# Differential attention layer followed by a grouped top-two mixture of experts

A Trainium2 kernel in raw Bass, and a series of changes to it. Each change is traced through the code, then its result is given.

`project` normalises and projects the tokens, `attend` runs differential attention, `mix_and_route` applies the output projection and the router, `run_experts` runs the experts and `finish` the last norm; each is a block of per-engine programs ordered only by semaphores. In `attend` a schedule `slots[n]` lets scoring run ahead of turning by `LEAD` cost units, one unit being 128 columns of a row. PE scores pieces into `ps_s`, VectorE moves them into `p0_ring` and `p1_ring`, ScalarE exponentiates them, and gpsimd scales the `p1` row by `coef` and adds it to the `p0` row, counting `scaled` and `mixed`. PE then transposes `p0` blocks into `ps_t` for the product with V, and `out` multiplies the result by the reciprocals in `inv`. Ring space is reused once `take` has waited for `turned` (`p0_ring`) and `mixed` (`p1_ring`).

## The inputs

The reference program's inputs, by name, type and shape:

~~~text
x: float32 [1, 2048, 1024]
rel_bias_table: float32 [32, 8]
norm_mix: float32 [1, 1024]
norm_ffn: float32 [1, 1024]
norm_final: float32 [1024]
diff_w_in: float32 [1, 1024, 3072]
diff_lambda_qk: float32 [1, 4, 64]
diff_subln: float32 [1, 128]
diff_w_out: float32 [1, 1024, 1024]
ret_w_in: float32 [0, 1024, 6144]
ret_w_out: float32 [0, 2048, 1024]
moe_w_group: float32 [1, 1024, 4]
moe_b_group: float32 [1, 4]
moe_w_expert: float32 [1, 1024, 32]
moe_b_expert: float32 [1, 32]
moe_w_gate: float32 [1, 32, 1024, 512]
moe_w_up: float32 [1, 32, 1024, 512]
moe_w_down: float32 [1, 32, 512, 1024]
~~~

## The kernel

This version passes the check below. Parts that the changes do not touch are left out, as marked.

~~~python
from contextlib import ExitStack
import concourse.bass as bass
from concourse import mybir
F32 = mybir.dt.float32
F32R = mybir.dt.float32r
I32 = mybir.dt.int32
U32 = mybir.dt.uint32
ALU = mybir.AluOpType
ACT = mybir.ActivationFunctionType
AX = mybir.AxisListType
P = 128
SEQ = 2048
D = 1024
TILES = SEQ // P
KC = D // P
HEADS = 8
HALF = 64
NEG = -1e30
LOWEST = -3e38
LAMBDA_INIT = 0.8 - 0.6
POOL_NOT = 20
def gate(eng, sem, value, passed):
    eng.wait_ge(sem, value)
    eng.sem_inc(passed, 1)
FIRST_QUAD = 2
# ... lines 26 to 31 left out
def project(nc, io, keep, scratch, sem):
    GROUPS = SEQ // 512
    WB = 256
    QKB = 2 * D // WB
    VB = D // WB
    BLOCKS = QKB + VB
    x_rows = io["x"].rearrange("o (t p) d -> (o t) p d", p=P)
    w_rows = io["diff_w_in"].rearrange("o (c p) n -> p (o c) n", p=P)
    with ExitStack() as ctx:
        def sb(name, shape, dt=F32):
            return ctx.enter_context(nc.sbuf_tensor(name, shape, dt))
# ... lines 43 to 57 left out
        ps = ctx.enter_context(nc.psum_tensor("ps1", [P, 8, 512], F32))
# ... lines 59 to 71 left out
        BANKS = 8
        MEASURED = 6
        TURNED0, HN_LO0, NORMED0, INVERTED0, SQUARED0 = 4, 2, 1, 1, 1
        QK_FILLS = QKB * BANKS
        V_FILLS = VB * TILES
# ... lines 77 to 128 left out
        def _(pool):
            pool.memset(ident[:, :], 1.0).then_inc(ident_set, 1)
            pool.wait_ge(ident_set, 1)
            pool.affine_select(out=ident[:, :], in_=ident[:, :], compare_op=ALU.is_equal, fill=0.0, base=0,
                               pattern=[[-1, P]], channel_multiplier=1).then_inc(ident_set, 1)
            pool.memset(eps[:, :], 1e-6).then_inc(eps_set, 1)
            pool.memset(flip[:, :], 1.0).then_inc(flip_set, 1)
            pool.wait_ge(flip_set, 1)
            pool.affine_select(out=flip[:, :], in_=flip[:, :], compare_op=ALU.is_equal, fill=0.0, base=-(P - 1),
                               pattern=[[1, P]], channel_multiplier=1).then_inc(flip_set, 1)
            with pool.Fori(0, BLOCKS) as b:
                gate(pool, w_split, b + 1, passed)
                pool.dma_start(w_raw[:, :, :], w_rows[:, :, bass.ds(b * WB, WB)]).then_inc(w_in, 16)
        @block.scalar
        def _(act):
            act.sem_inc(squared, 1)
            act.wait_ge(eps_set, 1)
            def measure(t):
                g, i = t // 4, t % 4
                act.wait_ge(x_in[g % 2 * 2 + i // 2], g // 2 * 32 + 32)
                act.wait_ge(squared, t + SQUARED0)
                nc.scalar.activation(ps[:, 6:8, :].rearrange("p a b -> p (a b)"), x_tile(g, i), ACT.Square,
                                     accum_out=sumsq[:, g % 2, i:i + 1]).then_inc(squared, 1)
                if i == 3:
                    act.wait_ge(squared, t + 1 + SQUARED0)
                    if g >= 2:
                        act.wait_ge(inverted, g - 1 + INVERTED0)
                    nc.scalar.activation(root[:, g % 2, :], sumsq[:, g % 2, :], ACT.Sqrt, bias=eps[:, 0:1],
                                         scale=1.0 / D).then_inc(rooted, 1)
            for t in range(MEASURED):
                measure(t)
            for t in range(TILES):
                act.wait_ge(turned, t + 1 + TURNED0)
                nc.scalar.activation(hnT_hi[:, :, t * P:(t + 1) * P], turned_tile(t), ACT.Copy).then_inc(hn_hi, 1)
                if t + MEASURED < TILES:
                    measure(t + MEASURED)
            def take(fill, n, slot_uses, dst, src):
                act.wait_ge(filled, fill + 1)
                act.wait_ge(stored[n % 4], slot_uses + 1)
                nc.scalar.activation(dst, src, ACT.Copy).then_inc(out_hi, 1)
            with act.Fori(0, QKB) as b:
                for n in range(8):
                    take(b * 8 + n + 1, n, b * 32 + 16 * (n // 4), stage[:, n % 4, 0:512], ps[:, n, :])
            act.wait_ge(out_lo, BANKS + QK_FILLS)
            with act.Fori(0, VB) as b:
                for n in range(TILES):
                    act.wait_ge(filled, b * TILES + (QK_FILLS + n + 2))
                    act.wait_ge(stored[n % 4], b * 64 + (QKB * 32 + 16 * (n // 4) + 1))
                    nc.scalar.activation(stage[:, n % 4, 0:WB].bitcast(F32), ps[:, n % 8, 0:WB], ACT.Copy).then_inc(out_lo, 1)
        @block.vector
        def _(dve):
# ... lines 180 to 186 left out
            nc.vector.tensor_scalar(z[:, 0:2 * P], ps[0:HEADS, 5, 0:2 * P], z0[:, 0:1], HALF ** 0.5,
                                    ALU.subtract, ALU.mult).then_inc(z_set, 1)
            dve.wait_ge(z_set, 2)
            nc.vector.memset(z[:, 2 * P:3 * P], NEG).then_inc(z_set, 1)
            dve.wait_ge(g_in, 16)
            def scale(t):
                g, i = t // 4, t % 4
                if i == 0:
                    dve.wait_ge(rooted, g + 1)
                    if g >= 2:
                        dve.wait_ge(normed, (g - 1) * 4 + NORMED0)
                    nc.vector.reciprocal(rstd[:, g % 2, :], root[:, g % 2, :]).then_inc(inverted, 1)
                    dve.wait_ge(inverted, g + 1 + INVERTED0)
                nc.vector.scalar_tensor_tensor(out=x_tile(g, i), in0=x_tile(g, i), scalar=rstd[:, g % 2, i:i + 1],
                                               in1=g_row[:, :], op0=ALU.mult, op1=ALU.mult).then_inc(normed, 1)
            def split(b, slot, freed=None):
                dve.wait_ge(w_in, b * 16 + 16)
                if freed is not None:
                    dve.wait_ge(filled, freed + 1)
                nc.vector.tensor_copy(w_hi[:, slot], w_raw[:, :, :]).then_inc(w_hi_set, 1)
                dve.wait_ge(w_hi_set, b + 1)
# ... lines 208 to 233 left out
        def _(pe):
# ... lines 235 to 239 left out
            for t in range(TILES):
# ... lines 241 to 245 left out
                for c in range(KC):
                    mm = pe.transpose(ps[:, (t % 3) * 2 + c // 4, (c % 4) * P:(c % 4 + 1) * P],
                                      x_tile(t // 4, t % 4)[:, c * P:(c + 1) * P], ident[:, :])
                mm.then_inc(turned, 1)
            TERMS = ((w_lo, hnT_hi), (w_hi, hnT_lo), (w_hi, hnT_hi))
            pe.wait_ge(tab_in, 48)
# ... lines 252 to 254 left out
            for k in range(4):
                mm = pe.matmul(ps[:, (2, 3, 6, 7)[k], :], flip[:, :], skewed[:, k * 512:(k + 1) * 512], start=True, stop=True)
            mm.then_inc(flipped, 1)
            pe.wait_ge(hn_lo, TILES + 2)
            with pe.Fori(0, QKB // 2) as b2:
                for half in range(2):
                    pe.wait_ge(w_split, b2 * 2 + (half + 2))
                    for n in range(8):
# ... lines 263 to 266 left out
                        for w, h in TERMS:
                            for c in range(KC):
                                mm = pe.matmul(ps[:, n, :], w[:, half, c, (n // 4) * P:(n // 4 + 1) * P],
                                               h[:, c, (n % 4) * 512:(n % 4 + 1) * 512], start=k == 0, stop=k == 23)
                                k += 1
                        mm.then_inc(filled, 1)
            with pe.Fori(0, VB // 2) as b2:
                for half in range(2):
                    pe.wait_ge(w_split, b2 * 2 + (QKB + half + 2))
                    for n in range(TILES):
                        pe.wait_ge(out_lo, b2 * (2 * TILES) + (QK_FILLS + half * TILES + n + 1))
                        k = 0
                        for w, h in TERMS:
                            for c in range(KC):
                                mm = pe.matmul(ps[:, n % 8, 0:WB], h[:, c, n * P:(n + 1) * P], w[:, half, c, :],
                                               start=k == 0, stop=k == 23)
                                k += 1
                        mm.then_inc(filled, 1)
def attend(nc, io, keep, scratch, sem):
    SCALE = HALF ** -0.5
    NEAR = 2 * P
    WIDE = 1024
    QUADS = (FIRST_QUAD, 0, 3, 1)
    LEAD = 72
    P0, P1 = 70 * 256, 24 * 256
    A_RING, V_LAG = 4, 2
    quads = [(h, j) for h in range(HEADS) for j in QUADS]
    rows = [(g, 4 * j + a) for g, (h, j) in enumerate(quads) for a in range(4)]
    pieces = []
    for r, (g, i) in enumerate(rows):
        w = (i + 1) * P
# ... lines 298 to 301 left out
    units = [(g, k) for g, (h, j) in enumerate(quads) for k in range(4 * j + 4)]
    NG, NR, NC, NU = len(quads), len(rows), len(pieces), len(units)
    first_piece = [min(c for c in range(NC) if pieces[c][0] == r) for r in range(NR)]
    last_piece = [max(c for c in range(NC) if pieces[c][0] == r) for r in range(NR)]
    first_unit = [min(u for u in range(NU) if units[u][0] == g) for g in range(NG)]
    last_unit = [max(u for u in range(NU) if units[u][0] == g) for g in range(NG)]
    def tiles(u):
        g, k = units[u]
        return 4 - max(0, k - 4 * quads[g][1])
    BEGIN, END = -LEAD // 4, NU + 8
    slots, c, scored_cost, turned_cost = {}, 0, 0.0, 4 * BEGIN
    for n in range(BEGIN, END):
        start = c
        while c < NC and scored_cost < turned_cost + LEAD:
            scored_cost += pieces[c][3] / (2 * P)
            c += 1
        slots[n] = range(start, c)
        turned_cost += tiles(n) if 0 <= n < NU else 4
    slot_of = {c: n for n, cs in slots.items() for c in cs}
    def ring(capacity):
# ... lines 322 to 355 left out
    with ExitStack() as ctx:
        def sb(name, shape, dt=F32):
            return ctx.enter_context(nc.sbuf_tensor(name, shape, dt))
        k_st = (keep["k0"], sb("k_st", [P, 2, SEQ], F32R))
        v_st = sb("v_st", [P, 2, TILES, P])
        p0_ring = sb("p0_ring", [P, P0])
        p1_ring = keep["p1_ring"]
        aT = sb("aT", [P, A_RING, 512])
        oT = sb("oT", [P, 512])
        o_sb = sb("o_sb", [P, 2, 4, P])
        sb("gap", [P, 3072])
        sb("q_first_place", [P, 2, 2, 512], F32R)
        q_st = (keep["q_first"], sb("q_second", [P, 2, 2, 512], F32R))
        sb("near_place", [P, 2, NEAR])
        near = keep["near_both"]
        top = sb("top", [P, 4, 2, 3])
        shift = sb("shift", [P, 8, 2])
        sums = sb("sums", [P, 8, 2])
        inv = sb("inv", [P, 16, 2])
        coef = sb("coef", [P, 8, 1])
        lq = sb("lq", [P, 4, HALF])
        dots = sb("dots", [P, 2])
        nil = sb("nil", [P, D // 4])
        edots = sb("edots", [P, 2])
        neg_lam = sb("neg_lam", [P, 1])
        ps_s = ctx.enter_context(nc.psum_tensor("ps_s", [P, 2, WIDE], F32))
        ps_t = ctx.enter_context(nc.psum_tensor("ps_t", [P, 2, 512], F32))
        ps_o = ctx.enter_context(nc.psum_tensor("ps_o", [P, 2, 512], F32))
# ... lines 384 to 394 left out
        block = ctx.enter_context(nc.Block())
        def p0(r, k0, k1):
            return p0_ring[:, p0_at[r] + k0:p0_at[r] + k1]
        def p1(r, k0, k1):
            return p1_ring[:, p1_at[r] + k0:p1_at[r] + k1]
        def load_k(eng, h):
# ... lines 401 to 411 left out
        def _(sp):
# ... lines 413 to 423 left out
            for n in range(BEGIN, END):
# ... lines 425 to 436 left out
                for g in range(NG):
                    if last_unit[g] + V_LAG + 4 == n:
                        h, j = quads[g]
                        gate(sp, o_set, g + 1, passed)
                        sp.dma_start(scratch["o"][j * 512:(j + 1) * 512, h * P:(h + 1) * P].rearrange("(a p) e -> p a e", a=4),
                                     o_sb[:, g % 2]).then_inc(o_out[g % 2], 16)
                if n == NU:
                    gate(sp, mixed, NR, passed)
                    sp.dma_start(keep["wo_raw"], io["diff_w_out"].rearrange("o (c p) n -> p (o c) n", p=P)
                                 [:, 0:KC // 2]).then_inc(wo_in, 16)
            sp.wait_ge(nil_out, 32)
            for k in range(2):
                sp.wait_ge(o_out[k], 16 * NG // 2)
        @block.gpsimd
        def _(pool):
            pool.memset(nil[:, :], 0.0).then_inc(nil_set, 1)
            for r, (g, i) in enumerate(rows):
                w = (i + 1) * P
                pool.wait_ge(coefed, r + 1)
                pool.tensor_scalar(p1(r, 0, w), p1(r, 0, w), coef[:, r % 8, :], 0.0, ALU.mult, ALU.add).then_inc(scaled, 1)
                pool.wait_ge(scaled, r + 1)
                pool.tensor_tensor(p0(r, 0, w), p0(r, 0, w), p1(r, 0, w), ALU.add).then_inc(mixed, 1)
        @block.scalar
        def _(act):
            act.wait_ge(dotted, 2)
            nc.scalar.activation(edots[:, :], dots[:, :], ACT.Exp).then_inc(lam_set, 1)
            for n in range(BEGIN, END):
                if 0 <= n < NU:
                    a0 = 4 - tiles(n)
                    act.wait_ge(turned, turn_of["T", n] + 1)
                    if n >= A_RING:
                        act.wait_ge(summed, n - A_RING + 1)
                    nc.scalar.activation(aT[:, n % A_RING, a0 * P:], ps_t[:, turn_of["T", n] % 2, a0 * P:],
                                         ACT.Copy).then_inc(t_out, 1)
                for g in range(NG):
                    if last_unit[g] + V_LAG == n:
                        act.wait_ge(summed, last_unit[g] + 1)
                        if g:
                            act.wait_ge(turned, turn_of["U", g - 1] + 1)
                        nc.scalar.activation(oT[:, :], ps_o[:, g % 2, :], ACT.Copy).then_inc(oT_set, 1)
                for r, m in exps[n]:
                    act.wait_ge(peaked, r + 1)
                    p = (p0, p1)[m](r, 0, (rows[r][1] + 1) * P)
                    nc.scalar.activation(p, p, ACT.Exp, bias=shift[:, r % 8, m:m + 1],
                                         accum_out=sums[:, r % 8, m:m + 1]).then_inc(raised, 1)
        @block.vector
        def _(dve):
            dve.wait_ge(lq_in, 16)
            for k in range(2):
                nc.vector.tensor_tensor_reduce(lq[:, 2 * k, :], lq[:, 2 * k, :], lq[:, 2 * k + 1, :], 1.0, 0.0,
                                               ALU.mult, ALU.add, dots[:, k:k + 1]).then_inc(dotted, 1)
            def set_lambda():
                dve.wait_ge(lam_set, 1)
                nc.vector.scalar_tensor_tensor(out=neg_lam[:, :], in0=edots[:, 1:2], scalar=LAMBDA_INIT,
                                               in1=edots[:, 0:1], op0=ALU.subtract, op1=ALU.subtract).then_inc(lam_set, 1)
                dve.wait_ge(lam_set, 2)
            def take(c):
# ... lines 494 to 499 left out
                if c == first_piece[r]:
                    if r % 16 == 0:
                        dve.wait_ge(k_in[h % 2], 48 * (h // 2 + 1))
                    if p0_frees[r] >= 0:
                        dve.wait_ge(turned, turn_of["T", last_unit[rows[p0_frees[r]][0]]] + 1)
                    if p1_frees[r] >= 0:
                        dve.wait_ge(mixed, p1_frees[r] + 1)
                p = (p0, p1)[m]
                dve.wait_ge(scored, c + 1)
                if far:
                    col = 0 if not last else 1
                    ins = nc.vector.tensor_scalar(p(r, k0, k0 + far), ps_s[:, c % 2, 0:far], SCALE, None,
                                                  ALU.mult, ALU.max, accum_out=top[:, r % 4, m, col:col + 1])
# ... lines 513 to 523 left out
                nc.vector.tensor_reduce(shift[:, r % 8, :], top[:, r % 4, :, first:3], AX.X, ALU.max,
                                        negate=True).then_inc(peaked, 1)
            def weigh(r):
                if r == 0:
                    set_lambda()
                dve.wait_ge(raised, 2 * r + 2)
                nc.vector.reciprocal(inv[:, r % 16, :], sums[:, r % 8, :]).then_inc(inverted, 1)
                if r >= 8:
                    dve.wait_ge(scaled, r - 7)
                dve.wait_ge(inverted, r + 1)
                nc.vector.scalar_tensor_tensor(out=coef[:, r % 8, :], in0=sums[:, r % 8, 0:1], scalar=neg_lam[:, 0:1],
                                               in1=inv[:, r % 16, 1:2], op0=ALU.mult, op1=ALU.mult).then_inc(coefed, 1)
            def out(g):
                t = turn_of["U", g]
                dve.wait_ge(turned, t + 1)
                if g >= 2:
                    dve.wait_ge(o_out[g % 2], 16 * (g // 2))
                r = 4 * g % 16
                nc.vector.tensor_tensor(o_sb[:, g % 2], ps_t[:, t % 2, :].rearrange("p (a e) -> p a e", a=4),
                                        inv[:, r:r + 4, 0:1].to_broadcast([P, 4, P]), ALU.mult).then_inc(o_set, 1)
            for n in range(BEGIN, END):
                for c in slots[n]:
                    take(c)
                    if c == last_piece[pieces[c][0]]:
# ... lines 548 to 554 left out
        def _(pe):
            def score(c):
# ... lines 557 to 567 left out
                for j in range(0, n, 512):
                    e = min(512, n - j)
                    for hl in (1, 0):
                        mm = pe.matmul(ps_s[:, c % 2, j:j + e], q_st[g % 2][:, hl, m, a * P:(a + 1) * P],
                                       k_st[h % 2][:, m, k0 + j:k0 + j + e], start=hl == 1, stop=hl == 0)
                mm.then_inc(scored, 1)
            def ps_t_free(t):
                if t >= 2:
                    kind, x = turns[t - 2]
                    if kind == "T":
                        pe.wait_ge(t_out, x + 1)
                    else:
                        pe.wait_ge(o_set, x + 1)
            def turn(u):
                g, k = units[u]
                t = turn_of["T", u]
                if u == first_unit[g]:
                    pe.wait_ge(mixed, 4 * g + 4)
                ps_t_free(t)
                for a in range(4 - tiles(u), 4):
                    mm = pe.transpose(ps_t[:, t % 2, a * P:(a + 1) * P], p0(4 * g + a, k * P, (k + 1) * P), ident[:, :])
                mm.then_inc(turned, 1)
            def add_v(u):
                g, k = units[u]
# ... lines 592 to 602 left out
            def turn_back(g):
# ... lines 604 to 606 left out
                for a in range(4):
                    mm = pe.transpose(ps_t[:, t % 2, a * P:(a + 1) * P], oT[:, a * P:(a + 1) * P], ident[:, :])
                mm.then_inc(turned, 1)
            for n in range(BEGIN, END):
                for c in slots[n]:
# ... lines 612 to 619 left out
EXPERTS = 32
GROUPS_E = 4
PER_GROUP = EXPERTS // GROUPS_E
FF = 512
FC = FF // P
ROUTES = GROUPS_E + EXPERTS
SLOTS = EXPERTS * SEQ + P
BLOCKS_MAX = 2 * SEQ // P + EXPERTS
COLS = 8
GS, DS = 4, 2
GC, DC = KC // GS, FC // DS
# ... lines 631 to 636 left out
def mix_and_route(nc, io, keep, scratch, sem):
    with ExitStack() as ctx:
        def sb(name, shape, dt=F32):
            return ctx.enter_context(nc.sbuf_tensor(name, shape, dt))
# ... lines 641 to 687 left out
        ps_a = ctx.enter_context(nc.psum_tensor("ps_a", [P, D], F32))
        ps_b = ctx.enter_context(nc.psum_tensor("ps_b", [P, D], F32))
        ps_c = ctx.enter_context(nc.psum_tensor("ps_c", [P, D], F32))
        ps_d = ctx.enter_context(nc.psum_tensor("ps_d", [P, 512], F32))
        ps_e = ctx.enter_context(nc.psum_tensor("ps_e", [P, 512], F32))
# ... lines 693 to 714 left out
        DEEP = 5
# ... lines 716 to 728 left out
        def has(at, lag):
            return 0 <= at - lag < TILES
# ... lines 731 to 735 left out
        def _(sp):
            sp.dma_start(o_t[:, 0, :], tile_of(scratch["o"], 0)).then_inc(o_in[0], 16)
            sp.dma_start(sub_g[:, :], io["diff_subln"].rearrange("o p -> p o")).then_inc(gain_in, 16)
            sp.dma_start(wo_raw[1][:, :, :], io["diff_w_out"].rearrange("o (c p) n -> p (o c) n", p=P)[:, KC // 2:]
                         ).then_inc(wo_in[1], 16)
            sp.dma_start(g2_row[:, :], io["norm_ffn"].to_broadcast([P, D])).then_inc(const_in, 16)
            sp.dma_start(w_r[:, :, 0:GROUPS_E], io["moe_w_group"].rearrange("o (c p) n -> p (o c) n", p=P)).then_inc(const_in, 16)
            sp.dma_start(w_r[:, :, GROUPS_E:], io["moe_w_expert"].rearrange("o (c p) n -> p (o c) n", p=P)).then_inc(const_in, 16)
            sp.dma_start(b_r[:, 0:GROUPS_E], io["moe_b_group"].to_broadcast([P, GROUPS_E])).then_inc(const_in, 16)
            sp.dma_start(b_r[:, GROUPS_E:], io["moe_b_expert"].to_broadcast([P, EXPERTS])).then_inc(const_in, 16)
            def step(n, par, at):
                if has(at, -1):
                    gate(sp, turned, n + TURNED0, passed)
                    sp.dma_start(o_t[:, 1 - par, :], tile_of(scratch["o"], n + 1)).then_inc(o_in[1 - par], 16)
                if has(at, 2):
                    t = n - 2
                    gate(sp, h2_set, t + 1, passed)
                    sp.dma_start(tile_of(scratch["x2"], t), x2[:, par, :]).then_inc(x2_out[par], 16)
                    sp.dma_start(tile_of(scratch["h2"], t), h2[:, par, :]).then_inc(h2_out[par], 16)
                if has(at, 0):
                    gate(sp, x2_out[par], uses(n, par) + OUT0, passed)
                    sp.dma_start(x2[:, par, :], x_rows[bass.ds(n, 1)].rearrange("o p d -> (o p) d")).then_inc(x_in[par], 16)
            steps(sp, step, before_loop=lambda: [load_gate_up(sp, io, keep["gu_raw"][:, 0], gu_in, 0, j) for j in range(GS)])
            for k in range(2):
                sp.wait_ge(x2_out[k], 8 * TILES + OUT0)
                sp.wait_ge(h2_out[k], 8 * TILES + OUT0)
            sp.wait_ge(tab_set, 1)
            sp.dma_start(scratch["tab"], tabi[:, :]).then_inc(tab_set, 16)
            sp.wait_ge(tab_set, 17)
        @block.gpsimd
        def _(pool):
            pool.memset(empty[:, :, :], 0).then_inc(made, 1)
            pool.memset(ones[:, :], 1.0).then_inc(made, 1)
            pool.memset(one_e[:, :], 1.0).then_inc(made, 1)
            pool.memset(before[:, :], 0.0).then_inc(made, 1)
            pool.memset(lg[:, :], LOWEST).then_inc(made, 1)
            pool.memset(eps5[:, :], 1e-5).then_inc(made, 1)
            pool.memset(eps6[:, :], 1e-6).then_inc(made, 1)
            pool.iota(iota_e[:, :], pattern=[[1, EXPERTS]], base=0, channel_multiplier=0).then_inc(made, 1)
            pool.iota(iota_p[:, :], pattern=[[0, 1]], base=0, channel_multiplier=1).then_inc(made, 1)
            pool.iota(lanes[:, :], pattern=[[1, SLOTS // P]], base=0, channel_multiplier=SLOTS // P).then_inc(made, 1)
            pool.wait_ge(made, 10)
            pool.affine_select(out=tri[:, :], in_=ones[:, :], compare_op=ALU.is_gt, fill=0.0, base=0,
                               pattern=[[1, P]], channel_multiplier=-1).then_inc(made, 1)
            pool.wait_ge(empty_set, 1)
            pool.dma_start(scratch["slots"].rearrange("(p n) o -> p (n o)", p=P),
                           empty[:, :, :].rearrange("p n o -> p (n o)")).then_inc(zeroed, 16)
            pool.wait_ge(zeroed, 16)
            def step(n, par, at):
                if has(at, 5):
                    t, q = n - 5, 1 - par
                    gate(pool, slot_set, t + (1 + SLOT0), passed)
                    for k in range(2):
                        pool.indirect_dma_start(scratch["slots"], bass.IndirectOffsetOnAxis(ap=slot[:, q, k:k + 1], axis=0),
                                                tokw[:, q, k, :], None).then_inc(scattered, 16)
                    gate(pool, scattered, t * 32 + 32, passed)
                    pool.sem_inc(freed, 1)
            steps(pool, step)
        @block.scalar
        def _(act):
            act.sem_inc(rooted2, ROOTED2_0)
            act.wait_ge(gain_set, 1)
            act.wait_ge(made, 10)
            def step(n, par, at):
                if has(at, 2):
                    t = n - 2
                    act.wait_ge(x2_set, t + (1 + X2_0))
                    act.wait_ge(rooted2, t + ROOTED2_0)
                    nc.scalar.activation(sq2[:, :], x2[:, par, :], ACT.Square, accum_out=ss2[:, :]).then_inc(squared2, 1)
                    act.wait_ge(squared2, t + 1)
                    nc.scalar.activation(rt2[:, :], ss2[:, :], ACT.Sqrt, bias=eps6[:, 0:1], scale=1.0 / D).then_inc(rooted2, 1)
                if has(at, 0):
                    act.wait_ge(o_in[par], uses(n, par) + 16)
                    act.wait_ge(summed, n + SUMMED0)
                    nc.scalar.activation(sq[:, :], o_t[:, par, :], ACT.Square).then_inc(squared, 1)
                    act.wait_ge(summed, n + (1 + SUMMED0))
                    nc.scalar.activation(rth[:, :], ssh[:, :], ACT.Sqrt, bias=eps5[:, 0:1], scale=1.0 / P).then_inc(rooted, 1)
                if has(at, 5):
                    q = 1 - par
                    act.wait_ge(chosen, (n - 5) * 13 + 13)
                    nc.scalar.activation(e5[:, q, :], x5[:, q, :], ACT.Exp).then_inc(exped, 1)
                if has(at, 0):
                    act.wait_ge(turned, n + (1 + TURNED0))
                    act.wait_ge(projected, n + (PROJECTED0 - 1))
                    nc.scalar.activation(oT_hi[:, par, :], ps_a[:, :], ACT.Copy, scale=sub_gs[:, 0:1]).then_inc(oT_hi_set, 1)
                if has(at, 2):
                    t = n - 2
                    act.wait_ge(turned2, t + 1)
                    act.wait_ge(routed, t + ROUTED0)
                    nc.scalar.activation(h2T[:, :], ps_c[:, :], ACT.Copy).then_inc(h2T_set, 1)
            def split_high():
                for half in range(2):
                    act.wait_ge(wo_in[half], 16)
                    for c in range(KC // 2):
                        nc.scalar.activation(wo_hi[:, half * (KC // 2) + c, :], wo_raw[half][:, c, :],
                                             ACT.Copy).then_inc(wo_hi_set, 1)
            steps(act, step, after_first=split_high)
        @block.vector
        def _(dve):
            dve.sem_inc(summed, SUMMED0)
            dve.sem_inc(oT_lo_set, OT_LO0)
            dve.sem_inc(x2_set, X2_0)
            dve.sem_inc(both_set, BOTH0)
            dve.sem_inc(slot_set, SLOT0)
            dve.sem_inc(freed, FREED0)
# ... lines 841 to 843 left out
            dve.wait_ge(gain_in, 16)
            nc.vector.tensor_scalar(sub_gs[:, :], sub_g[:, :], 1.0 - LAMBDA_INIT, None, ALU.mult).then_inc(gain_set, 1)
            dve.wait_ge(made, 10)
            nc.vector.tensor_scalar(empty[:, :, 0], lanes[:, :], P - 1, SEQ, ALU.bitwise_and, ALU.bitwise_or
# ... lines 848 to 850 left out
            dve.wait_ge(index_set, 2)
            nc.vector.tensor_scalar(tok_f[:, 0:1], iota_pf[:, :], -float(P), None, ALU.add).then_inc(index_set, 1)
            dve.wait_ge(index_set, 3)
            def chain(done, first):
                k = [0]
                def link(ins, alone=False):
                    k[0] += 1
                    ins.then_inc(done, 1)
                    if alone:
                        gate(dve, done, first + k[0], passed)
                    else:
                        dve.wait_ge(done, first + k[0])
                return link
            def step(n, par, at):
                if has(at, 2):
                    t = n - 2
                    dve.wait_ge(x_in[par], uses(t, par) + 16)
                    dve.wait_ge(projected, t + (1 + PROJECTED0))
                    nc.vector.tensor_tensor(x2[:, par, :], ps_b[:, :], x2[:, par, :], ALU.add).then_inc(x2_set, 1)
                    dve.wait_ge(rooted2, t + (1 + ROOTED2_0))
                    nc.vector.reciprocal(ri2[:, :], rt2[:, :]).then_inc(inverted2, 1)
                    dve.wait_ge(inverted2, t + 1)
                    dve.wait_ge(h2_out[par], uses(t, par) + OUT0)
                    nc.vector.scalar_tensor_tensor(out=h2[:, par, :], in0=x2[:, par, :], scalar=ri2[:, 0:1],
                                                   in1=g2_row[:, :], op0=ALU.mult, op1=ALU.mult).then_inc(h2_set, 1)
                if has(at, 0):
                    dve.wait_ge(squared, n + 1)
                    nc.vector.tensor_reduce(ssh[:, :], sq[:, :].rearrange("p (h e) -> p h e", h=HEADS), AX.X,
                                            ALU.add).then_inc(summed, 1)
                    dve.wait_ge(rooted, n + 1)
                    nc.vector.reciprocal(rih[:, :], rth[:, :]).then_inc(inverted, 1)
                    dve.wait_ge(inverted, n + 1)
                    ot = o_t[:, par, :].rearrange("p (h e) -> p h e", h=HEADS)
                    nc.vector.tensor_tensor(ot, ot, rih[:, :].unsqueeze(2).to_broadcast([P, HEADS, P]),
                                            ALU.mult).then_inc(normed, 1)
                if has(at, 4):
                    choose(n - 4, par)
# ... lines 888 to 894 left out
            def choose(t, q):
                link = chain(chosen, t * 13)
                dve.wait_ge(routed, t + (1 + ROUTED0))
                nc.vector.tensor_tensor(lg[:, 0:GROUPS_E], ps_d[:, 0:GROUPS_E], b_r[:, 0:GROUPS_E], ALU.add)
                link(nc.vector.tensor_tensor(le[:, :], ps_d[:, GROUPS_E:ROUTES], b_r[:, GROUPS_E:], ALU.add), True)
# ... lines 900 to 915 left out
                link(nc.vector.tensor_scalar(own[:, q, 1, :], iota_ef[:, :], eid[:, q, 1:2], None, ALU.is_equal))
                nc.vector.tensor_tensor(both[:, q, :], own[:, q, 0, :], own[:, q, 1, :], ALU.add).then_inc(both_set, 1)
            def place(t, q):
                link = chain(placed, t * 9)
# ... lines 920 to 925 left out
                                                    in1=rank[:, q, :], op0=ALU.mult, op1=ALU.add))
                link(nc.vector.tensor_scalar(tok_f[:, 0:1], tok_f[:, 0:1], float(P), None, ALU.add))
                gate(dve, exped, t + 1, passed)
                link(nc.vector.tensor_reduce(e_sum[:, :], e5[:, q, 0:GROUPS_E], AX.X, ALU.add))
                link(nc.vector.scalar_tensor_tensor(out=den[:, :], in0=e5[:, q, 4:5], scalar=1.0, in1=e_sum[:, :],
                                                    op0=ALU.add, op1=ALU.mult))
                dve.wait_ge(freed, t + (FREED0 - 1))
                weight = tokw[:, q, :, 1].bitcast(F32)
                link(nc.vector.reciprocal(weight[:, 0:1], den[:, :]))
                link(nc.vector.tensor_tensor(weight[:, 1:2], weight[:, 0:1], e5[:, q, 4:5], ALU.mult))
                nc.vector.tensor_copy(tokw[:, q, :, 0], tok_f[:, 0:1].to_broadcast([P, 2]))
                link(nc.vector.tensor_tensor(before[:, :], before[:, :], both[:, q, :], ALU.add))
                nc.vector.tensor_copy(slot[:, q, :], slot_f[:, :]).then_inc(slot_set, 1)
# ... lines 939 to 963 left out
            link(nc.vector.tensor_tensor(tabf[:, 6:7], iota_pf[:, 0:1], tabf[:, 5:6], ALU.subtract))
            link(nc.vector.tensor_scalar(tabf[:, 6:7], tabf[:, 6:7], float(P), None, ALU.mult))
            link(nc.vector.scalar_tensor_tensor(out=tabf[:, 1:2], in0=tabf[:, 0:1], scalar=float(SEQ), in1=tabf[:, 6:7],
                                                op0=ALU.mult, op1=ALU.add))
            link(nc.vector.tensor_copy(tabi[:, :], tabf[:, :]))
            nc.vector.tensor_scalar(tabi[:, 5:6], tabi[:, 0:1], 1, 1, ALU.bitwise_and, ALU.bitwise_xor).then_inc(tab_set, 1)
        @block.tensor
        def _(pe):
            pe.sem_inc(turned, TURNED0)
            pe.sem_inc(projected, PROJECTED0)
            pe.sem_inc(routed, ROUTED0)
            pe.sem_inc(h2T_set, H2T0)
            pe.wait_ge(made, 11)
            def step(n, par, at):
                if has(at, 1):
                    t, q = n - 1, 1 - par
                    pe.wait_ge(oT_lo_set, t + (1 + OT_LO0))
                    pe.wait_ge(x2_set, t + X2_0)
                    k = 0
                    for o, w in ((oT_lo, wo_hi), (oT_hi, wo_lo), (oT_hi, wo_hi)):
                        for c in range(KC):
# ... lines 985 to 987 left out
                            k += 1
                    mm.then_inc(projected, 1)
                if has(at, 0):
                    pe.wait_ge(normed, n + 1)
                    pe.wait_ge(oT_lo_set, n + OT_LO0)
                    for c in range(KC):
                        mm = pe.transpose(ps_a[:, c * P:(c + 1) * P], o_t[:, par, c * P:(c + 1) * P], ident[:, :])
                    mm.then_inc(turned, 1)
                if has(at, 2):
                    t = n - 2
                    pe.wait_ge(h2_set, t + 1)
                    pe.wait_ge(h2T_set, t + H2T0)
                    for c in range(KC):
                        mm = pe.transpose(ps_c[:, c * P:(c + 1) * P], h2[:, par, c * P:(c + 1) * P], ident[:, :])
                    mm.then_inc(turned2, 1)
                if has(at, 3):
                    t = n - 3
                    pe.wait_ge(h2T_set, t + (1 + H2T0))
                    if at > 3:
                        pe.wait_ge(chosen, t * 13 + -12)
                    for c in range(KC):
                        mm = pe.matmul(ps_d[:, 0:ROUTES], h2T[:, c * P:(c + 1) * P], w_r[:, c, :], start=c == 0,
                                       stop=c == KC - 1)
                    mm.then_inc(routed, 1)
                if has(at, 4):
                    t, q = n - 4, par
# ... lines 1014 to 1023 left out
def run_experts(nc, io, keep, scratch, sem):
    with ExitStack() as ctx:
        def sb(name, shape, dt=F32):
            return ctx.enter_context(nc.sbuf_tensor(name, shape, dt, align_bytes=64))
        ctx.enter_context(nc.sbuf_tensor("gu_place", [P, 2, GS, GC, 2, FF], F32))
# ... lines 1029 to 1043 left out
        ps_x = ctx.enter_context(nc.psum_tensor("ps_x", [P, D], F32))
        ps_g = ctx.enter_context(nc.psum_tensor("ps_g", [P, 2, FF], F32))
        ps_h = ctx.enter_context(nc.psum_tensor("ps_h", [P, FF], F32))
        ps_y = ctx.enter_context(nc.psum_tensor("ps_y", [P, D], F32))
# ... lines 1048 to 1059 left out
        EARLY, LATE = range(GS // 4), range(GS // 4, GS)
        COL_EXPERT, COL_LIST, COL_NEXT, COL_FIRST, COL_BLOCKS, COL_HALF, COL_MOST = 0, 1, 2, 3, 4, 5, 7
# ... lines 1062 to 1069 left out
        def _(sp):
            sp.dma_start(table[:, :], scratch["tab"].rearrange("(o p) c -> o (p c)", o=1)).then_inc(table_in, 16)
            def load_down(e):
                for j in range(DS):
                    gate(sp, d_split, e * DS + (j + 1), passed)
                    sp.dma_start(d_raw[:, j, :, :], expert_rows(io["moe_w_down"], e, j, DC)).then_inc(d_in[j], 16)
            def load_next(e):
                for j in range(GS):
                    gate(sp, gu_in[j], e * 32, passed)
                    if e >= 2:
                        gate(sp, gu_split, (e - 2) * GS + (GU_SPLIT0 + j + 1), passed)
                    load_gate_up(sp, io, gu_raw[:, e % 2], gu_in, e, j)
            load_down(0)
            load_next(1)
            for e in range(1, EXPERTS):
                if e + 1 < EXPERTS:
                    load_next(e + 1)
                load_down(e)
# ... lines 1088 to 1280 left out
def finish(nc, io, keep, scratch, sem, out):
    with ExitStack() as ctx:
        def sb(name, shape, dt=F32):
            return ctx.enter_context(nc.sbuf_tensor(name, shape, dt))
# ... lines 1285 to 1291 left out
        GROUPS = (0, 1, 2, 2, 3, 3, 3, 3, 4, 4, 4, 4, 5, 5, 5, 5)
# ... lines 1293 to 1299 left out
        def _(sp):
            for t in range(TILES):
                sp.dma_start(acc[:, t, :], x2_rows[t]).then_inc(x_in[GROUPS[t]], 16)
                if t == 0:
                    sp.dma_start(g_row[:, :], io["norm_final"].rearrange("(o d) -> o d", o=1).to_broadcast([P, D])).then_inc(g_in, 16)
            for t in range(TILES):
                gate(sp, done, t + 1, passed)
                sp.dma_start(out_rows[t], acc[:, t, :]).then_inc(stored, 16)
            sp.wait_ge(stored, 16 * TILES)
        @block.gpsimd
        def _(pool):
            pool.memset(eps[:, :], 1e-6).then_inc(eps_set, 1)
        @block.scalar
        def _(act):
            act.wait_ge(eps_set, 1)
            for t in range(TILES):
                act.wait_ge(x_in[GROUPS[t]], 16 * GROUPS.count(GROUPS[t]))
                if t:
                    act.wait_ge(squared, t)
                nc.scalar.activation(sq[:, :], acc[:, t, :], ACT.Square, accum_out=ss[:, t:t + 1]).then_inc(squared, 1)
                act.wait_ge(squared, t + 1)
                nc.scalar.activation(rt[:, t:t + 1], ss[:, t:t + 1], ACT.Sqrt, bias=eps[:, 0:1], scale=1.0 / D).then_inc(rooted, 1)
        @block.vector
        def _(dve):
            dve.wait_ge(g_in, 16)
            for t in range(TILES):
                dve.wait_ge(rooted, t + 1)
                nc.vector.reciprocal(ri[:, t:t + 1], rt[:, t:t + 1]).then_inc(inverted, 1)
                dve.wait_ge(inverted, t + 1)
                nc.vector.scalar_tensor_tensor(out=acc[:, t, :], in0=acc[:, t, :], scalar=ri[:, t:t + 1], in1=g_row[:, :],
                                               op0=ALU.mult, op1=ALU.mult).then_inc(done, 1)
def build(nc, io, out):
    with ExitStack() as ctx:
        sems = {}
        def sem(name):
            if name not in sems:
                sems[name] = ctx.enter_context(nc.semaphore(name))
            return sems[name]
        def sb(name, shape, dt=F32):
            return ctx.enter_context(nc.sbuf_tensor(name, shape, dt))
        keep = {"ident": sb("ident", [P, P]), "ident_set": sem("ident_set")}
        scratch = {
            "qk": nc.dram_tensor("qk", (2 * HEADS, 2, P, SEQ), F32).ap(),
            "v": nc.dram_tensor("v", (HEADS, TILES, P, P), F32).ap(),
            "z": nc.dram_tensor("z_rows", (HEADS, 3 * P), F32).ap(),
            "near": nc.dram_tensor("near_rows", (HEADS, P, 2 * P), F32).ap(),
            "o": nc.dram_tensor("o_rows", (SEQ, D), F32).ap(),
            "x2": nc.dram_tensor("x2_rows", (SEQ + P, D), F32).ap(),
            "h2": nc.dram_tensor("h2_rows", (SEQ + P, D), F32).ap(),
            "slots": nc.dram_tensor("slots", (SLOTS, 2), I32).ap(),
            "tab": nc.dram_tensor("tab", (P, COLS), I32).ap(),
        }
        ctx.enter_context(nc.sbuf_tensor("edge", [P, 24], F32, side="right"))
        p1 = ctx.enter_context(ExitStack())
        with nc.sbuf_tensor("w_raw", [P, KC, D // 4], F32, side="right") as w_raw:
            with nc.sbuf_tensor("stage", [P, 4, D], F32R, side="right") as stage:
                keep["w_raw"], keep["stage"] = w_raw, stage
        keep["p1_ring"] = p1.enter_context(nc.sbuf_tensor("p1_ring", [P, 24 * 256], F32, side="right"))
        with nc.sbuf_tensor("xt", [P, 4, D], F32, side="right") as xt:
            keep["xt"] = xt
        k0 = ctx.enter_context(ExitStack())
        keep["k0"] = k0.enter_context(nc.sbuf_tensor("k0", [P, 2, SEQ], F32R, side="right"))
        with nc.sbuf_tensor("hn_place", [P, 2, KC, SEQ], F32):
            with nc.sbuf_tensor("q_first", [P, 2, 2, 512], F32R) as q_first:
                keep["q_first"] = q_first
                with nc.sbuf_tensor("w_place", [P, 2, D], F32):
                    with nc.sbuf_tensor("near_both", [P, 2, 2 * P], F32) as near_both:
# ... lines 1367 to 1371 left out
        with nc.sbuf_tensor("gu_raw", [P, 2, GS, GC, 2, FF], F32) as gu_raw:
            keep["gu_raw"] = gu_raw
        with nc.sbuf_tensor("gu_first", [P, GS, GC, 2, FF], F32):
# ... lines 1375 to 1378 left out
_INS = ["x", "rel_bias_table", "norm_mix", "norm_ffn", "norm_final", "diff_w_in", "diff_lambda_qk", "diff_subln",
# ... lines 1380 to 1390 left out
def kernel(**inputs):
# ... lines 1392 to 1396 left out
    for name in _INS:
        a = np.ascontiguousarray(inputs[name])
        arrays["in_" + name] = a
        io[name] = nc.dram_tensor("in_" + name, a.shape, mybir.dt.from_np(a.dtype), kind="ExternalInput").ap()
    a = distance_buckets()
    arrays["in_bucket_of_distance"] = a
    io["bucket_of_distance"] = nc.dram_tensor("in_bucket_of_distance", a.shape, F32, kind="ExternalInput").ap()
    out = nc.dram_tensor("out", (1, SEQ, D), F32, kind="ExternalOutput").ap()
# ... lines 1405 to 1407 left out
~~~

## The check

Each version is built for the chip and then run in the instruction-level simulator with its race detector on. The run must end, and the outputs must be finite and agree with the reference within bounds. A version can fail by a data race (a PSUM bank conflict among them), a semaphore race, a deadlock, NaN or inf, wrong values, a read of memory that it has not written, or a refusal by the build. The simulator fills memory that was never written with NaN and refuses most reads of bytes that still belong to an earlier tile.

## Change 1, to the kernel above

~~~diff
--- before.py
+++ after.py
@@ -305,6 +305,10 @@
     last_piece = [max(c for c in range(NC) if pieces[c][0] == r) for r in range(NR)]
     first_unit = [min(u for u in range(NU) if units[u][0] == g) for g in range(NG)]
     last_unit = [max(u for u in range(NU) if units[u][0] == g) for g in range(NG)]
+    def parts(r):
+        w = (rows[r][1] + 1) * P
+        return [(0, w)] if w <= WIDE else [(0, WIDE // 2), (WIDE // 2, w)]
+    mixed_parts = [sum(len(parts(x)) for x in range(r)) for r in range(NR + 1)]
     def tiles(u):
         g, k = units[u]
         return 4 - max(0, k - 4 * quads[g][1])
@@ -441,7 +445,7 @@
                         sp.dma_start(scratch["o"][j * 512:(j + 1) * 512, h * P:(h + 1) * P].rearrange("(a p) e -> p a e", a=4),
                                      o_sb[:, g % 2]).then_inc(o_out[g % 2], 16)
                 if n == NU:
-                    gate(sp, mixed, NR, passed)
+                    gate(sp, mixed, mixed_parts[NR], passed)
                     sp.dma_start(keep["wo_raw"], io["diff_w_out"].rearrange("o (c p) n -> p (o c) n", p=P)
                                  [:, 0:KC // 2]).then_inc(wo_in, 16)
             sp.wait_ge(nil_out, 32)
@@ -503,7 +507,7 @@
                     if p0_frees[r] >= 0:
                         dve.wait_ge(turned, turn_of["T", last_unit[rows[p0_frees[r]][0]]] + 1)
                     if p1_frees[r] >= 0:
-                        dve.wait_ge(mixed, p1_frees[r] + 1)
+                        dve.wait_ge(mixed, mixed_parts[p1_frees[r] + 1])
                 p = (p0, p1)[m]
                 dve.wait_ge(scored, c + 1)
                 if far:
@@ -529,7 +533,7 @@
                 dve.wait_ge(raised, 2 * r + 2)
                 nc.vector.reciprocal(inv[:, r % 16, :], sums[:, r % 8, :]).then_inc(inverted, 1)
                 if r >= 8:
-                    dve.wait_ge(scaled, r - 7)
+                    dve.wait_ge(scaled, mixed_parts[r - 7])
                 dve.wait_ge(inverted, r + 1)
                 nc.vector.scalar_tensor_tensor(out=coef[:, r % 8, :], in0=sums[:, r % 8, 0:1], scalar=neg_lam[:, 0:1],
                                                in1=inv[:, r % 16, 1:2], op0=ALU.mult, op1=ALU.mult).then_inc(coefed, 1)
@@ -581,8 +585,10 @@
             def turn(u):
                 g, k = units[u]
                 t = turn_of["T", u]
-                if u == first_unit[g]:
-                    pe.wait_ge(mixed, 4 * g + 4)
+                if k == 0:
+                    pe.wait_ge(mixed, mixed_parts[4 * g + 3] + 1)
+                if k == WIDE // 2 // P:
+                    pe.wait_ge(mixed, mixed_parts[4 * g + 4])
                 ps_t_free(t)
                 for a in range(4 - tiles(u), 4):
                     mm = pe.transpose(ps_t[:, t % 2, a * P:(a + 1) * P], p0(4 * g + a, k * P, (k + 1) * P), ident[:, :])
~~~

The change adds `parts` and `mixed_parts`, which count one or two pieces per row, and restates the waits on `mixed` and `scaled` in sp, `take`, `weigh` and `turn` in those counts. Two things are to be checked: whether the gpsimd block's increments of `mixed` and `scaled` match the counts waited for, and whether each wait in `turn` covers the `p0` columns transposed after it.

The gpsimd block is untouched: per row it issues one `tensor_scalar` that counts `scaled` and one `tensor_tensor` that counts `mixed`, so `mixed` is r + 1 after row r. `parts` gives two pieces to rows with i >= 8. Group 0 (j = 2) adds 8 to `mixed_parts` and rows 4 to 6 add 3, so `mixed_parts[7]` is 11.

`p1_ring` has 6144 columns. Rows 7 to 10 need 512 + 1664 + 1792 + 1920 = 5888, and row 6 another 384, so row 10 must reuse row 6's space: `p1_frees[10]` is at least 6. `take` then waits for `mixed` at 11 or more. The eleventh increment is row 10's own. It needs `weigh(10)`, which needs `raised` at 22, which needs row 10's `peaked`, issued by VectorE behind this wait. gpsimd stops at `pool.wait_ge(coefed, r + 1)`, and the circle is closed.

In `turn`, `mixed_parts[4 * g + 3] + 1` is never below 4g + 4, so its columns are covered. `weigh(19)` (20 against at most 19) and sp (192 against 128) are unreachable too, but come later.

Verdict: it deadlocks.

Result: the version deadlocked.

~~~text
DeadlockException: Deadlock detected!
simulate(): machine quiescent with 25 timeline(s) still parked — deadlock:
  core 0 I-2378: parked on SemWait { wait: SyncWait { sync_type: semaphore, id: 136, ant_name: Some("b_scored"), wait_mode: sem_ge_imm, wait_value: Some(40), wait_reg: None }, receive_overhead_ns: 0 }
  core 0 I-2735: parked on SemWait { wait: SyncWait { sync_type: semaphore, id: 141, ant_name: Some("b_coefed"), wait_mode: sem_ge_imm, wait_value: Some(10), wait_reg: None }, receive_overhead_ns: 35 }
  core 0 I-2737: parked on DeviceAcquire { device: Engine { engine: Pool, component: WAIT_STAGE }, role: OTHER, parts: DeviceParts { mask: 65535, mode: 0 } }
  core 0 I-2739: parked on DeviceAcquire { device: Engine { engine: Pool, component: WAIT_STAGE }, role: OTHER, parts: DeviceParts { mask: 65535, mode: 0 } }
[cut]
~~~

## Change 2, to the kernel above

~~~diff
--- before.py
+++ after.py
@@ -305,6 +305,10 @@
     last_piece = [max(c for c in range(NC) if pieces[c][0] == r) for r in range(NR)]
     first_unit = [min(u for u in range(NU) if units[u][0] == g) for g in range(NG)]
     last_unit = [max(u for u in range(NU) if units[u][0] == g) for g in range(NG)]
+    def parts(r):
+        w = (rows[r][1] + 1) * P
+        return [(0, w)] if w <= WIDE else [(0, WIDE // 2), (WIDE // 2, w)]
+    mixed_parts = [sum(len(parts(x)) for x in range(r)) for r in range(NR + 1)]
     def tiles(u):
         g, k = units[u]
         return 4 - max(0, k - 4 * quads[g][1])
@@ -441,7 +445,7 @@
                         sp.dma_start(scratch["o"][j * 512:(j + 1) * 512, h * P:(h + 1) * P].rearrange("(a p) e -> p a e", a=4),
                                      o_sb[:, g % 2]).then_inc(o_out[g % 2], 16)
                 if n == NU:
-                    gate(sp, mixed, NR, passed)
+                    gate(sp, mixed, mixed_parts[NR], passed)
                     sp.dma_start(keep["wo_raw"], io["diff_w_out"].rearrange("o (c p) n -> p (o c) n", p=P)
                                  [:, 0:KC // 2]).then_inc(wo_in, 16)
             sp.wait_ge(nil_out, 32)
@@ -450,12 +454,14 @@
         @block.gpsimd
         def _(pool):
             pool.memset(nil[:, :], 0.0).then_inc(nil_set, 1)
-            for r, (g, i) in enumerate(rows):
-                w = (i + 1) * P
+            for r in range(NR):
                 pool.wait_ge(coefed, r + 1)
-                pool.tensor_scalar(p1(r, 0, w), p1(r, 0, w), coef[:, r % 8, :], 0.0, ALU.mult, ALU.add).then_inc(scaled, 1)
-                pool.wait_ge(scaled, r + 1)
-                pool.tensor_tensor(p0(r, 0, w), p0(r, 0, w), p1(r, 0, w), ALU.add).then_inc(mixed, 1)
+                for n, (c0, c1) in enumerate(parts(r)):
+                    done = mixed_parts[r] + n + 1
+                    pool.tensor_scalar(p1(r, c0, c1), p1(r, c0, c1), coef[:, r % 8, :], 0.0, ALU.mult, ALU.add
+                                       ).then_inc(scaled, 1)
+                    pool.wait_ge(scaled, done)
+                    pool.tensor_tensor(p0(r, c0, c1), p0(r, c0, c1), p1(r, c0, c1), ALU.add).then_inc(mixed, 1)
         @block.scalar
         def _(act):
             act.wait_ge(dotted, 2)
@@ -503,7 +509,7 @@
                     if p0_frees[r] >= 0:
                         dve.wait_ge(turned, turn_of["T", last_unit[rows[p0_frees[r]][0]]] + 1)
                     if p1_frees[r] >= 0:
-                        dve.wait_ge(mixed, p1_frees[r] + 1)
+                        dve.wait_ge(mixed, mixed_parts[p1_frees[r] + 1])
                 p = (p0, p1)[m]
                 dve.wait_ge(scored, c + 1)
                 if far:
@@ -529,7 +535,7 @@
                 dve.wait_ge(raised, 2 * r + 2)
                 nc.vector.reciprocal(inv[:, r % 16, :], sums[:, r % 8, :]).then_inc(inverted, 1)
                 if r >= 8:
-                    dve.wait_ge(scaled, r - 7)
+                    dve.wait_ge(scaled, mixed_parts[r - 7])
                 dve.wait_ge(inverted, r + 1)
                 nc.vector.scalar_tensor_tensor(out=coef[:, r % 8, :], in0=sums[:, r % 8, 0:1], scalar=neg_lam[:, 0:1],
                                                in1=inv[:, r % 16, 1:2], op0=ALU.mult, op1=ALU.mult).then_inc(coefed, 1)
~~~

The change makes gpsimd scale and add rows wider than `WIDE` in two column parts, and restates the waits in sp, `take` and `weigh` in `mixed_parts` counts. Two things are to be checked: whether the `scaled` wait in `weigh` covers every read of the `coef` slot it rewrites, and whether the `mixed` wait in `turn` covers all four rows of group `g`.

`weigh(r)` rewrites `coef[:, r % 8, :]`, last read for row r - 8 by one or two `tensor_scalar` instructions. These are the `scaled` increments up to `mixed_parts[r - 7]`; for r = 8 that is 2, both parts of row 0. The wait covers every read and is reachable, since row 0 needs only `coefed` at 1. In `take`, `mixed_parts[p1_frees[r] + 1]` counts every part of the freed row, and sp's `mixed_parts[NR]` is all 192 increments.

`turn` still waits `4 * g + 4` at `first_unit[g]`. Group 0 has j = 2, so its rows have i = 8 to 11 and two parts each: increments 1 and 2 are row 0, 3 and 4 row 1, 5 and 6 row 2, 7 and 8 row 3. At unit 0 PE waits for 4, then, with `tiles(0)` = 4, transposes columns 0 to 127 of `p0` for rows 0 to 3.

Row 2's block lies in columns 0 to 511, which gpsimd's `tensor_tensor` rewrites under increment 5. `ps_t_free` concerns `ps_t` alone. PE's read of row 2 in `p0_ring` is therefore unordered against gpsimd's write, a data race.

Verdict: it fails with a data race.

Result: the version failed with a data race.

~~~text
RaceCondition: Single-core race (core 0)
READ(p0_ring) without proper synchronization with prior op WRITE(p0_ring) which is Pool instruction #34, but this READ is only synchronized with Pool instructions through #32.
Prior Instruction I-2715 :  PL TensorTensor wait:S[b_scaled]>=5 out=[dt.float32@p0_ring_set+2432:[[17920, 128], [1, 512]]] in=[dt.float32@p0_ring_set+2432:[[17920, 128], [1, 512]], dt.float32@p1_ring_set+2432:[[6144, 128], [1, 512]]] op=AluOpType.add  update:S[b_mixed]++1
Current Instruction I-7437 :  PE Matmult out=[dt.float32@ps_t_set+256:[[1024, 128], [1, 128]]] in=[dt.float32@ident_set:[[128, 128], [1, 128]], dt.float32@p0_ring_set+2432:[[17920, 128], [1, 128]]] start_tensor_calc=True stop_tensor_calc=True is_transpose=True tile_size=(128, 128) tile_position=(0, 0) 
~~~

## Change 3, to the kernel above

~~~diff
--- before.py
+++ after.py
@@ -305,6 +305,10 @@
     last_piece = [max(c for c in range(NC) if pieces[c][0] == r) for r in range(NR)]
     first_unit = [min(u for u in range(NU) if units[u][0] == g) for g in range(NG)]
     last_unit = [max(u for u in range(NU) if units[u][0] == g) for g in range(NG)]
+    def parts(r):
+        w = (rows[r][1] + 1) * P
+        return [(0, w)] if w <= WIDE else [(0, WIDE // 2), (WIDE // 2, w)]
+    mixed_parts = [sum(len(parts(x)) for x in range(r)) for r in range(NR + 1)]
     def tiles(u):
         g, k = units[u]
         return 4 - max(0, k - 4 * quads[g][1])
@@ -441,7 +445,7 @@
                         sp.dma_start(scratch["o"][j * 512:(j + 1) * 512, h * P:(h + 1) * P].rearrange("(a p) e -> p a e", a=4),
                                      o_sb[:, g % 2]).then_inc(o_out[g % 2], 16)
                 if n == NU:
-                    gate(sp, mixed, NR, passed)
+                    gate(sp, mixed, mixed_parts[NR], passed)
                     sp.dma_start(keep["wo_raw"], io["diff_w_out"].rearrange("o (c p) n -> p (o c) n", p=P)
                                  [:, 0:KC // 2]).then_inc(wo_in, 16)
             sp.wait_ge(nil_out, 32)
@@ -450,12 +454,14 @@
         @block.gpsimd
         def _(pool):
             pool.memset(nil[:, :], 0.0).then_inc(nil_set, 1)
-            for r, (g, i) in enumerate(rows):
-                w = (i + 1) * P
+            for r in range(NR):
                 pool.wait_ge(coefed, r + 1)
-                pool.tensor_scalar(p1(r, 0, w), p1(r, 0, w), coef[:, r % 8, :], 0.0, ALU.mult, ALU.add).then_inc(scaled, 1)
-                pool.wait_ge(scaled, r + 1)
-                pool.tensor_tensor(p0(r, 0, w), p0(r, 0, w), p1(r, 0, w), ALU.add).then_inc(mixed, 1)
+                for n, (c0, c1) in enumerate(parts(r)):
+                    done = mixed_parts[r] + n + 1
+                    pool.tensor_scalar(p1(r, c0, c1), p1(r, c0, c1), coef[:, r % 8, :], 0.0, ALU.mult, ALU.add
+                                       ).then_inc(scaled, 1)
+                    pool.wait_ge(scaled, done)
+                    pool.tensor_tensor(p0(r, c0, c1), p0(r, c0, c1), p1(r, c0, c1), ALU.add).then_inc(mixed, 1)
         @block.scalar
         def _(act):
             act.wait_ge(dotted, 2)
@@ -529,7 +535,7 @@
                 dve.wait_ge(raised, 2 * r + 2)
                 nc.vector.reciprocal(inv[:, r % 16, :], sums[:, r % 8, :]).then_inc(inverted, 1)
                 if r >= 8:
-                    dve.wait_ge(scaled, r - 7)
+                    dve.wait_ge(scaled, mixed_parts[r - 7])
                 dve.wait_ge(inverted, r + 1)
                 nc.vector.scalar_tensor_tensor(out=coef[:, r % 8, :], in0=sums[:, r % 8, 0:1], scalar=neg_lam[:, 0:1],
                                                in1=inv[:, r % 16, 1:2], op0=ALU.mult, op1=ALU.mult).then_inc(coefed, 1)
@@ -581,8 +587,10 @@
             def turn(u):
                 g, k = units[u]
                 t = turn_of["T", u]
-                if u == first_unit[g]:
-                    pe.wait_ge(mixed, 4 * g + 4)
+                if k == 0:
+                    pe.wait_ge(mixed, mixed_parts[4 * g + 3] + 1)
+                if k == WIDE // 2 // P:
+                    pe.wait_ge(mixed, mixed_parts[4 * g + 4])
                 ps_t_free(t)
                 for a in range(4 - tiles(u), 4):
                     mm = pe.transpose(ps_t[:, t % 2, a * P:(a + 1) * P], p0(4 * g + a, k * P, (k + 1) * P), ident[:, :])
~~~

The change makes gpsimd process wide rows in two column parts, restates the waits in sp and `weigh` in `mixed_parts` counts, and splits the wait in `turn` by column part. Two things are to be checked: whether the waits in `turn` cover the `p0` columns each unit transposes, and whether the `mixed` wait in `take` covers the last read of the `p1_ring` space being reused.

gpsimd now counts one or two `mixed` per row. At k = 0 PE waits `mixed_parts[4 * g + 3] + 1`: every part of the first three rows and the first part of the fourth, for group 0 the count 7. In a wide row that part is columns 0 to 511, units k = 0 to 3. At `WIDE // 2 // P` = 4 it waits for the whole group, 8. Narrow rows have one part, so the first wait already covers them. `turn` holds, and `weigh` and sp count parts as well.

`take` keeps `dve.wait_ge(mixed, p1_frees[r] + 1)`, a count of rows. Rows 0 to 6 are 1152, 1280, 1408, 1536, 128, 256 and 384 wide, together 6144, all of `p1_ring`. Rows 7 (512) and 8 (1664) then take 2176 columns: row 0's 1152 and 1024 of row 1's. So `p1_frees[8]` is 1 and the wait is for 2.

Increments 1 and 2 are both row 0's; row 1's are 3 and 4. VectorE may write row 8's first `m = 1` piece over row 1's columns while gpsimd's `tensor_tensor` for row 1 has yet to read them: a race on `p1_ring`.

Verdict: it fails with a data race.

Result: the version failed with a data race.

~~~text
RaceCondition: Single-core race (core 0)
WRITE(p1_ring) without proper synchronization with prior op READ(p1_ring) which is Pool instruction #30, but this WRITE is only synchronized with Pool instructions through #28.
Prior Instruction I-2708 :  PL TensorTensor wait:S[b_scaled]>=3 out=[dt.float32@p0_ring_set+1152:[[17920, 128], [1, 512]]] in=[dt.float32@p0_ring_set+1152:[[17920, 128], [1, 512]], dt.float32@p1_ring_set+1152:[[6144, 128], [1, 512]]] op=AluOpType.add  update:S[b_mixed]++1
[cut]
~~~

## Change 4, to the kernel above

~~~diff
--- before.py
+++ after.py
@@ -287,8 +287,8 @@
     NEAR = 2 * P
     WIDE = 1024
     QUADS = (FIRST_QUAD, 0, 3, 1)
-    LEAD = 72
-    P0, P1 = 70 * 256, 24 * 256
+    LEAD0, LEAD = 72, 104
+    P0, P1 = 86 * 256, 24 * 256
     A_RING, V_LAG = 4, 2
     quads = [(h, j) for h in range(HEADS) for j in QUADS]
     rows = [(g, 4 * j + a) for g, (h, j) in enumerate(quads) for a in range(4)]
@@ -308,11 +308,11 @@
     def tiles(u):
         g, k = units[u]
         return 4 - max(0, k - 4 * quads[g][1])
-    BEGIN, END = -LEAD // 4, NU + 8
+    BEGIN, END = -LEAD0 // 4, NU + 8
     slots, c, scored_cost, turned_cost = {}, 0, 0.0, 4 * BEGIN
     for n in range(BEGIN, END):
         start = c
-        while c < NC and scored_cost < turned_cost + LEAD:
+        while c < NC and scored_cost < turned_cost + min(LEAD, LEAD0 + max(0, n)):
             scored_cost += pieces[c][3] / (2 * P)
             c += 1
         slots[n] = range(start, c)
@@ -362,16 +362,15 @@
         p1_ring = keep["p1_ring"]
         aT = sb("aT", [P, A_RING, 512])
         oT = sb("oT", [P, 512])
-        o_sb = sb("o_sb", [P, 2, 4, P])
-        sb("gap", [P, 3072])
         sb("q_first_place", [P, 2, 2, 512], F32R)
         q_st = (keep["q_first"], sb("q_second", [P, 2, 2, 512], F32R))
         sb("near_place", [P, 2, NEAR])
         near = keep["near_both"]
+        o_sb = sb("o_sb", [P, 2, 4, P])
         top = sb("top", [P, 4, 2, 3])
         shift = sb("shift", [P, 8, 2])
         sums = sb("sums", [P, 8, 2])
-        inv = sb("inv", [P, 16, 2])
+        inv = sb("inv", [P, 32, 2])
         coef = sb("coef", [P, 8, 1])
         lq = sb("lq", [P, 4, HALF])
         dots = sb("dots", [P, 2])
@@ -527,18 +526,18 @@
                 if r == 0:
                     set_lambda()
                 dve.wait_ge(raised, 2 * r + 2)
-                nc.vector.reciprocal(inv[:, r % 16, :], sums[:, r % 8, :]).then_inc(inverted, 1)
+                nc.vector.reciprocal(inv[:, r % 32, :], sums[:, r % 8, :]).then_inc(inverted, 1)
                 if r >= 8:
                     dve.wait_ge(scaled, r - 7)
                 dve.wait_ge(inverted, r + 1)
                 nc.vector.scalar_tensor_tensor(out=coef[:, r % 8, :], in0=sums[:, r % 8, 0:1], scalar=neg_lam[:, 0:1],
-                                               in1=inv[:, r % 16, 1:2], op0=ALU.mult, op1=ALU.mult).then_inc(coefed, 1)
+                                               in1=inv[:, r % 32, 1:2], op0=ALU.mult, op1=ALU.mult).then_inc(coefed, 1)
             def out(g):
                 t = turn_of["U", g]
                 dve.wait_ge(turned, t + 1)
                 if g >= 2:
                     dve.wait_ge(o_out[g % 2], 16 * (g // 2))
-                r = 4 * g % 16
+                r = 4 * g % 32
                 nc.vector.tensor_tensor(o_sb[:, g % 2], ps_t[:, t % 2, :].rearrange("p (a e) -> p a e", a=4),
                                         inv[:, r:r + 4, 0:1].to_broadcast([P, 4, P]), ALU.mult).then_inc(o_set, 1)
             for n in range(BEGIN, END):
~~~

The change ramps the scoring lead from 72 to 104, enlarges `p0_ring`, drops `gap`, moves `o_sb` after `near_place`, and deepens `inv` to 32 rows. Two things are to be checked: whether `q_first_place` and `near_place` still cover the addresses of `q_first` and `near_both`, and whether no `inv` slot is rewritten by `weigh` before `out` has read it.

Ahead of `q_first_place` stood `k_st` 4096, `v_st` 4096, `p0_ring` 17920, `aT` 2048, `oT` 512, `o_sb` 1024 and `gap` 3072 words, together 32768, the size of `hn_place`, behind which `q_first` was placed. Now 4096 + 4096 + 22016 + 2048 + 512 is again 32768. `q_first_place` and `q_second` (2048 each) match `q_first` and `w_place`, so `near_place` still meets `near_both`; `o_sb` lies behind it.

`weigh(r)` fills slot r % 32 and `out(g)` reads slots 4g % 32 onward, its own four rows. The first rewrite is row 4g + 32. Eight groups cost 272 units and `p0_ring` holds 172, so that row's `take` waits for `turned` through the last unit of group g + 2 or later. Group g's `turn_back` lies before those turns in PE's program order. Two turns after it, `ps_t_free` made PE wait for `o_set` at g + 1. Thus `out(g)` has finished before the slot is rewritten.

Ring and lead both grow by 32 units, so the ring's margin of 68 is kept. In the second head row 26 comes closest: it starts at unit 215 and waits for group 2, which ends at 110, 105 units back against a lead of 104, so it waits for turns of earlier slots.

Verdict: it passes the check.

Result: the version passed the check.
